# A change to a kernel

A Trainium2 kernel in raw Bass. Each change is traced through the code before it is run; then its result is given, and at the end why.

## The inputs

From the reference program:

~~~python
D_MODEL = 1024
BATCH = 1
SEQ = 1024
DEPTH = 2
DEC_BATCH = 1
DEC_SEQ = 32
PAST_LEN = 2048
CHUNK = 64
EPS = 1e-6
DH = 64
H_A = D_MODEL // (2 * DH)
A_W = H_A * DH
H_I = 8
D_I = 64
K_TOP = 256
QBLK = 64
N_BUCKETS = 32
T5_MAX_DIST = 1024
DK_B = 128
DV_B = 128
H_B = D_MODEL // (2 * DV_B)
B_KW = H_B * DK_B
B_VW = H_B * DV_B
H_C = D_MODEL // DH
C_W = H_C * DH
C_BACK = 8
C_WIN = C_BACK * CHUNK
REL_CLIP = 128
D_FF = ((-(-8 * D_MODEL // 3) + 255) // 256) * 256
N_EVEN = (DEPTH + 1) // 2
N_ODD = DEPTH // 2
EVEN_SIZES = (A_W, A_W, A_W, H_I * D_I, D_I, H_I, B_KW, B_KW, B_VW, B_VW)
EVEN_IN = sum(EVEN_SIZES)
kernel_name = "hybrid_streaming_dsa_hgrn2_chunkband"
F32 = jnp.float32
_drawn_inputs = setup_inputs
def setup_inputs(seed: int = 0) -> dict:
    key = jax.random.key(seed)
    ks = jax.random.split(key, 26)
    def nrm(k, shape, s):
        return jax.random.normal(k, shape, F32) * s
    c_buf = min(C_WIN, PAST_LEN)
    return {
        "x_prompt": nrm(ks[0], (BATCH, SEQ, D_MODEL), 1.0),
        "x_sample": nrm(ks[1], (DEC_BATCH, DEC_SEQ, D_MODEL), 1.0),
        "c_prompt": nrm(ks[2], (BATCH, D_MODEL), 1.0),
        "c_sample": nrm(ks[3], (DEC_BATCH, D_MODEL), 1.0),
        "cache_a_k": nrm(ks[4], (N_EVEN, DEC_BATCH, PAST_LEN, H_A, DH), 1.0),
        "cache_a_v": nrm(ks[5], (N_EVEN, DEC_BATCH, PAST_LEN, H_A, DH), 1.0),
        "cache_a_kidx": nrm(ks[6], (N_EVEN, DEC_BATCH, PAST_LEN, D_I), 1.0),
        "state_b": nrm(ks[7], (N_EVEN, DEC_BATCH, H_B, DK_B, DV_B), 0.5),
        "cache_c_k": nrm(ks[8], (N_ODD, DEC_BATCH, c_buf, H_C, DH), 1.0),
        "cache_c_v": nrm(ks[9], (N_ODD, DEC_BATCH, c_buf, H_C, DH), 1.0),
        "w_ada": nrm(ks[10], (DEPTH, D_MODEL, 6 * D_MODEL), 0.3 * D_MODEL ** -0.5),
        "b_ada": nrm(ks[11], (DEPTH, 6 * D_MODEL), 0.02),
        "norm_mix": 1.0 + nrm(ks[12], (DEPTH, D_MODEL), 0.05),
        "norm_ffn": 1.0 + nrm(ks[13], (DEPTH, D_MODEL), 0.05),
        "norm_final": 1.0 + nrm(ks[14], (D_MODEL,), 0.05),
        "w_in_even": nrm(ks[15], (N_EVEN, D_MODEL, EVEN_IN), D_MODEL ** -0.5),
        "w_out_even": nrm(ks[16], (N_EVEN, A_W + B_VW, D_MODEL), (A_W + B_VW) ** -0.5),
        "t5_table": nrm(ks[17], (N_BUCKETS, H_A), 0.5),
        "lb_logits": nrm(ks[18], (N_EVEN + 1, B_KW), 0.5),
        "norm_b_out": 1.0 + nrm(ks[19], (N_EVEN, B_VW), 0.05),
        "w_in_odd": nrm(ks[20], (N_ODD, D_MODEL, 3 * C_W), D_MODEL ** -0.5),
        "w_out_odd": nrm(ks[21], (N_ODD, C_W, D_MODEL), C_W ** -0.5),
        "rel_table_c": nrm(ks[22], (N_ODD, 2 * REL_CLIP + 1, H_C), 0.5),
        "w_ffn_gate": nrm(ks[23], (DEPTH, D_MODEL, D_FF), D_MODEL ** -0.5),
        "w_ffn_up": nrm(ks[24], (DEPTH, D_MODEL, D_FF), D_MODEL ** -0.5),
        "w_ffn_down": nrm(ks[25], (DEPTH, D_FF, D_MODEL), D_FF ** -0.5),
    }
def setup_inputs(seed=0):
    import zlib
    import numpy as np
    out = dict(_drawn_inputs(seed))
    spreads = {}
    factors = {'cache_a_k': 5.438,
     'cache_a_v': 4.295,
     'cache_a_kidx': 4.522,
     'cache_c_k': 5.286,
     'cache_c_v': 4.239,
     'norm_ffn': 4.753,
     't5_table': 8.0,
     'norm_b_out': 8.0,
     'rel_table_c': 7.034}
    for name, (base, spread) in spreads.items():
        noise = np.random.default_rng([zlib.crc32(name.encode()), seed]).standard_normal(out[name].shape)
        drawn = base * np.exp(spread * noise) if base else spread * noise
        out[name] = __import__('jax').numpy.asarray(drawn.astype(out[name].dtype))
    for name, factor in factors.items():
        out[name] = (out[name] * factor).astype(out[name].dtype)
    return out
~~~

## The kernel

This version passes the check below. Parts that the changes do not touch are left out, as marked.

~~~python
import math
from contextlib import ExitStack
import numpy as np
import concourse.bass as bass
from concourse import mybir
F32 = mybir.dt.float32
I32 = mybir.dt.int32
I16 = mybir.dt.int16
BF16 = mybir.dt.bfloat16
F32R = mybir.dt.float32r
ACT = mybir.ActivationFunctionType
ALU = mybir.AluOpType
AX_X = mybir.AxisListType.X
P = 128
# ... lines 15 to 17 left out
S = 32
N = T + S
# ... lines 20 to 28 left out
CHUNK = 64
# ... lines 30 to 34 left out
MASKED = -1e30
# ... lines 36 to 48 left out
    def sb(self, name, shape, dt=F32):
        return self.stack.enter_context(self.nc.sbuf_tensor(name, shape, dt))
    def ps(self, name, shape, dt=F32):
        return self.stack.enter_context(self.nc.psum_tensor(name, shape, dt))
    def sem(self, name):
        self.sems.append(self.nc.alloc_semaphore(name))
        return self.sems[-1]
# ... lines 56 to 88 left out
BLOCK, HALF, KH = N // 4, N // 2, KD // 2
# ... lines 90 to 103 left out
        self.units = [("out", j, 0, KD) for j in range(KD // 2)] + [("up", f, 0, KD) for f in range(KF)]
# ... lines 105 to 164 left out
        self.place, self.before, held, narrow, wide = [], [], {}, 0, 0
# ... lines 166 to 178 left out
        self.act_no = [sum(self.by_act[:i]) for i in range(len(self.slots))]
# ... lines 180 to 184 left out
QUAD = 4 * KH * HALF
AHEAD = 6
# ... lines 187 to 189 left out
        after = base + 14 * QUAD
# ... lines 191 to 196 left out
class WeightsAhead:
# ... lines 198 to 217 left out
    def split(self, pool, i):
        u, n = divmod(i, 4)
        own = self.raw[u][:, KH * P * n:KH * P * n + KH * P]
        pool.wait_ge(self.w_in[u], 32)
        pool.tensor_copy(self.hi[:, i], own).then_inc(self.w_hi, 1)
        pool.wait_ge(self.w_hi, i + 1)
        pool.tensor_tensor(self.lo[:, i], own, self.hi[:, i].bitcast(F32), ALU.subtract).then_inc(self.w_lo, 1)
    def done(self, pool):
        pool.wait_ge(self.w_lo, AHEAD)
def trunk_phase(nc, io, l, x, c, places, early, next_pair=None, samples_stored=None):
    last = l == 1
    plan = TrunkPlan(last)
    units, events = plan.units, plan.events
# ... lines 231 to 234 left out
    with Tools(nc) as m:
# ... lines 236 to 246 left out
        quad = {q: [at(f"quad{q}_{s}", [P, KH, HALF], F32R, h * QUAD) for s, h in zip(("hi", "lo"), homes[q])] for q in homes}
# ... lines 248 to 281 left out
        out_done, out_added, out_squared, out_summed = (
            m.sem(f"{name}_out_{s}") for s in ("done", "added", "squared", "summed"))
# ... lines 284 to 297 left out
        added, squared, summed, ssq_ready, root, inverse = (
            m.sem(f"{name}_{s}") for s in ("added", "squared", "summed", "ssq", "root", "inverse"))
        scaled, h_hi, h_ready = (m.sem(f"{name}_{s}") for s in ("scaled", "h_hi", "h_ready"))
        pool_summed, spread = m.sem(f"{name}_pool_summed"), m.sem(f"{name}_spread")
        copied, stored = m.sem(f"{name}_copied"), [m.sem(f"{name}_stored{b}") for b in range(3)]
        y_stored = m.sem(f"{name}_y_stored")
        ahead = next_pair(m, base + 11 * QUAD) if next_pair else None
# ... lines 305 to 373 left out
        def sources(eng, b, half):
            ks, cols = slice(KH * half, KH * half + KH), slice(BLOCK * b, BLOCK * b + BLOCK)
# ... lines 376 to 442 left out
        def _(pool):
            def split(u, n, own):
                i = plan.slot_no[u, n]
                hi, lo = slot(u, n)
                width = own.shape[-1]
                if plan.by_act[i]:
                    pool.wait_ge(act_hi, plan.act_no[i] + 1)
                else:
                    slot_free(pool, i)
                    pool.tensor_copy(hi[:, 0:width], own).then_inc(w_hi, 1)
                    pool.wait_ge(w_hi, i + 1 - plan.act_no[i] - AHEAD)
                pool.tensor_tensor(lo[:, 0:width], own, hi[:, 0:width].bitcast(F32), ALU.subtract).then_inc(w_ready, 1)
# ... lines 455 to 704 left out
        def _(act):
# ... lines 706 to 728 left out
            def upper(product, k):
                if product in (M1, M2, B12, M3):
# ... lines 731 to 734 left out
                    for lo, hi, s in HALF_SPANS[h]:
                        own = slice(lo - HALF * h, hi - HALF * h)
                        done = act.activation(quad[product][0][:, k, own], source[product][:, k, own], ACT.Identity,
                                              bias=up_shift[:, first + k, s:s + 1])
# ... lines 739 to 964 left out
        def _(dve):
# ... lines 966 to 1120 left out
            def norm(t):
                dve.wait_ge(root, t + 1)
                dve.reciprocal(rstd[t % 2][:], rstd[t % 2][:]).then_inc(inverse, 1)
                dve.wait_ge(inverse, t + 1)
# ... lines 1125 to 1138 left out
            def token_inverses(t):
                dve.wait_ge(root, t + 1)
                dve.reciprocal(token_root[:, t, :], token_root[:, t, :]).then_inc(inverse, 1)
            def scale(k, t):
                lo, hi = THIRDS[t]
                dve.wait_ge(spread, t + 1)
                dve.scalar_tensor_tensor(out=x[:, k, lo:hi], in0=x[:, k, lo:hi], scalar=gain[:, k:k + 1],
                                         in1=pair[3][:, t % 2, 0:THIRD], op0=ALU.mult, op1=ALU.mult).then_inc(scaled, 1)
            dve.memset(eps[:], EPS).then_inc(eps_set, 1)
            for b in range(4):
                for k in range(KD):
                    cols = slice(BLOCK * b, BLOCK * b + BLOCK)
# ... lines 1151 to 1235 left out
def score_offset(i):
    return P * i * (i + 1) // 2
SAMPLE_KEYS = PAST + S
SAMPLE_AT = score_offset(TILES)
def choosing(m, score, mask_sample_dram, room):
# ... lines 1241 to 1252 left out
    def count_rows(dve, r, compare, bound):
        for j, (p, at, width) in enumerate(rows):
# ... lines 1255 to 1257 left out
            last = dve.tensor_scalar(marks[n % 2][0:p, 0:width], score[0:p, at:at + width], bound(p, j), 0.0, compare,
                                     ALU.add, accum_out=count[0:p, j:j + 1]).then_inc(marked, 1)
        dve.wait_ge(marked, R * (r + 1))
    def choose(dve):
# ... lines 1262 to 1266 left out
        dve.tensor_scalar(keep[:], count[:], float(KTOP), -1.0, ALU.is_ge, ALU.mult).then_inc(kept, 1)
# ... lines 1268 to 1271 left out
        for r in range(31):
# ... lines 1273 to 1277 left out
            dve.tensor_scalar(keep[:], count[:], float(KTOP), -1.0, ALU.is_ge, ALU.mult).then_inc(kept, 1)
# ... lines 1279 to 1285 left out
        dve.tensor_scalar(wanted[:], count[:], -1.0, float(KTOP), ALU.mult, ALU.add).then_inc(kept, 1)
        dve.wait_ge(kept, 33)
        for j, (p, at, width) in enumerate(rows):
# ... lines 1289 to 1291 left out
            dve.tensor_tensor_scan(rank, equal, equal, 0.0, ALU.add, ALU.max).then_inc(matched, 1)
            dve.wait_ge(matched, 4 * j + 2)
            dve.scalar_tensor_tensor(out=equal, in0=rank, scalar=wanted[0:p, j:j + 1], in1=equal,
                                     op0=ALU.is_le, op1=ALU.mult).then_inc(matched, 1)
            dve.wait_ge(matched, 4 * j + 3)
            dve.scalar_tensor_tensor(out=equal, in0=own, scalar=bound(p, j), in1=equal,
                                     op0=ALU.is_gt, op1=ALU.add).then_inc(matched, 1)
            dve.wait_ge(matched, 4 * j + 4)
            dve.tensor_scalar(own, equal, -1.0, -MASKED, ALU.add, ALU.mult).then_inc(masked, 1)
            if j:
                dve.wait_ge(masked, j)
        for i in range(2):
            end = score_offset(i + 1)
            dve.memset(score[:, score_offset(i):end], 0.0).then_inc(masked, 1)
# ... lines 1306 to 1312 left out
FRONT_TOKENS = 2 * P
FRONT_CHUNKS = [KI] + list(range(QI, QI + 4)) + list(range(QB, QB + 8)) + list(range(KA, KA + 4)) + \
    list(range(QA, QA + 4)) + list(range(GB, GB + 4))
ADA_REST = range(ADA_FIRST, ADA_GROUPS)
class FrontPlan:
    def __init__(self):
        pairs = [tuple(FRONT_CHUNKS[n:n + 2]) for n in range(0, Z0_CHUNKS, 2)]
        units = [("z", p) for p in pairs]
        self.units = units[:7] + [("tok", 2), ("tok", 3)] + units[7:] + [("tok", 0), ("tok", 1)]
# ... lines 1322 to 1353 left out
def front_phase(nc, io, moving, low_at, score, c, next_pair):
    plan = FrontPlan()
    units, steps = plan.units, plan.steps
    with Tools(nc) as m:
# ... lines 1358 to 1392 left out
        summed, root, inverse, unit_ready, gain_step = (m.sem(f"f_{x}") for x in ("summed", "root", "inverse", "unit", "gain"))
        modulated, h_hi, h_ready = (m.sem(f"f_{x}") for x in ("modulated", "h_hi", "h_ready"))
        choose, store_mask = choosing(m, score, io["mask_s"], q)
        ahead = next_pair(m, raw_at)
# ... lines 1397 to 1537 left out
        def _(pe):
            def index_unit(n):
                i, rows, pair, src, lo, wide, at = plan.index[n]
                cols = slice(P * i - FRONT_TOKENS, P * i - FRONT_TOKENS + rows)
# ... lines 1542 to 1548 left out
                for hd in range(2):
                    half = slice(DH * hd, DH * hd + DH)
                    keys = past if src == "past" else (ki_low if hd else ki)
# ... lines 1552 to 1554 left out
            def ada_item(what, g):
# ... lines 1556 to 1581 left out
                for j in range(2):
                    for k in range(KD):
                        part = slice(32 * (k % 4), 32 * (k % 4) + 32)
# ... lines 1585 to 1656 left out
        def _(act):
# ... lines 1658 to 1664 left out
            def ada_item(what, g):
# ... lines 1666 to 1670 left out
                elif what == "turn":
                    act.wait_ge(ada_turned, g + 1)
                    modf = c.mod[:].rearrange("p l j k s -> p (l j k) s")
                    for j in range(ADA_GROUP):
                        at = g * ADA_GROUP + j
                        done = act.activation(modf[:, at, :], turn_bank(g)[:, 2 * j:2 * j + 2], ACT.Identity,
                                              bias=c.b_ada[:, at:at + 1])
# ... lines 1678 to 1717 left out
            def roots(t):
                lo, hi = THIRDS[t]
                act.wait_ge(summed, KD * t + KD)
                act.activation(rstd[:, lo:hi], acc[t][:, 0:THIRD], ACT.Sqrt, bias=eps[:, 0:1], scale=1.0 / D).then_inc(root, 1)
# ... lines 1722 to 1775 left out
        def _(dve):
            dve.memset(eps[:], EPS).then_inc(eps_set, 1)
            def odd_squares(t):
                lo, hi = THIRDS[t]
                dve.wait_ge(x_in[t], 32)
                for k in range(1, KD, 2):
# ... lines 1782 to 1784 left out
                    dve.tensor_tensor(stage[n % 3][:], x_of(k)[:, lo:hi], x_of(k)[:, lo:hi], ALU.mult).then_inc(squares[1], 1)
            def inverse_roots(t):
                lo, hi = THIRDS[t]
                dve.wait_ge(root, t + 1)
                dve.reciprocal(rstd[:, lo:hi], rstd[:, lo:hi]).then_inc(inverse, 1)
            def units_of(t):
                lo, hi = THIRDS[t]
                dve.wait_ge(inverse, t + 1)
                for k in range(KD):
                    dve.tensor_tensor(x_of(k)[:, lo:hi], x_of(k)[:, lo:hi], rstd[:, lo:hi], ALU.mult).then_inc(unit_ready, 1)
# ... lines 1795 to 1806 left out
            dve.tensor_scalar(gain, c.mod[:, 0, 1], 1.0, None, ALU.add).then_inc(gain_step, 1)
            dve.wait_ge(gain_step, 1)
            dve.tensor_tensor(gain, gain, c.norms[:, 0].unsqueeze(2).to_broadcast([P, KD, 2]), ALU.mult).then_inc(gain_step, 1)
# ... lines 1810 to 1816 left out
            for t in range(3):
                for k in range(KD):
                    for lo, hi, of in THIRD_SPANS[t]:
                        done = dve.tensor_scalar(x_of(k)[:, lo:hi], x_of(k)[:, lo:hi], gain[:, k, of:of + 1],
                                                 shift[:, k, of:of + 1], ALU.mult, ALU.add)
# ... lines 1822 to 1826 left out
            dve.tensor_scalar(w_index[:, 0:TILES, :], ada_acc[:, 0:HA * TILES].rearrange("p (i h) -> p i h", h=HA),
                              HA ** -0.5, None, ALU.mult)
            dve.tensor_scalar(w_index[0:S, TILES, :], ada_acc[0:S, HA * TILES:HA * TILES + HA], HA ** -0.5, None, ALU.mult
# ... lines 1830 to 1832 left out
            for n, (i, rows, pair, src, lo, wide, at) in enumerate(plan.index):
                dve.wait_ge(relu_ready, n + 1)
                out = score[0:rows, at:at + wide]
                for hd in range(2):
                    by = w_index[0:rows, i, 2 * pair + hd:2 * pair + hd + 1]
                    if pair == hd == 0:
                        dve.tensor_scalar(out, relu[n % 2][0:rows, hd, 0:wide], by, None, ALU.mult).then_inc(scored, 1)
                    else:
                        dve.wait_ge(scored, 2 * n + hd if hd else 2 * first[at] + 2)
                        dve.scalar_tensor_tensor(out=out, in0=relu[n % 2][0:rows, hd, 0:wide], scalar=by, in1=out,
                                                 op0=ALU.mult, op1=ALU.add).then_inc(scored, 1)
                first[at] = n
            dve.wait_ge(scored, 2 * len(plan.index))
            for i in range(2, TILES):
                end = score_offset(i + 1)
                dve.memset(score[0:CHUNK, end - CHUNK:end], OUT_OF_REACH).then_inc(fenced, 1)
            dve.wait_ge(fenced, TILES - 2)
            choose(dve)
class SampleSide:
    def __init__(self, k_past, v_past, past, skew, length, shift, mask_dram):
        self.k_past, self.v_past, self.past = k_past, v_past, past
        self.skew, self.length, self.shift, self.mask_dram = skew, length, shift, mask_dram
        self.keys, self.blocks = past + S, past // P
        self.pieces = [(lo, min(lo + 1024, self.keys)) for lo in range(0, self.keys, 1024)]
        self.quads = [(lo, min(lo + 4, self.blocks)) for lo in range(0, self.blocks, 4)]
class FirstPair:
    def __init__(self, m, name, z, q0, k0, skew, width, at):
        nc = m.nc
        self.at, self.end = at, at + 8 * width + 8 * T
        self.bias = nc.alloc_sbuf_tensor_at(f"{name}_bias0", [P, 2, width], F32, offset=at)
        self.q, self.k = (nc.alloc_sbuf_tensor_at(f"{name}_{x}0", [P, T], F32, offset=at + 8 * width + 4 * T * n)
                          for n, x in enumerate("qk"))
        self.sources = (z[q0][:, 0:T], z[k0][:, 0:T], shifted(skew[0:2], P, width + P - 1, P - 1, width))
        self.landed = m.sem(f"{name}_first")
    def loads(self, sp):
        q, k, bias = self.sources
        sp.dma_start(self.bias[:], bias).then_inc(self.landed, 16)
# ... lines 1870 to 1873 left out
def attention_phase(nc, name, io, z, q0, k0, vt, v0, skew, width, heads, back, mask, side, ident, mix, first, s_stored, early=None, next_weights=None):
    pairs = heads // 2
    keys = [P * min(i + 1, (back or TILES) + 1) for i in range(TILES)]
    units = [(g, i) for g in range(pairs) for i in range(TILES)]
    U = len(units)
    blocks = [keys[i] // P for _, i in units]
    groups = [(2 * n + 3) // 4 for n in blocks]
# ... lines 1881 to 1887 stand in the diff
                turn_no[s - 2, j] = len(by_act)
                by_act.append((s - 2 + j) % 2 == 0)
    G = heads // 4
    quads = side.quads + [(side.blocks, side.blocks + 1)]
    side_turn_no, side_out_no = {}, {}
    for s in range(G + 2):
# ... lines 1894 to 1900 left out
    act_no = [sum(by_act[:n]) for n in range(len(by_act) + 1)]
    last_turn = [turn_no[u, groups[u] - 1] for u in range(U)]
    with Tools(nc) as m:
        def sb(tile, shape):
            if nc.sbuf_base <= first.at < nc.sbuf_base + 4 * math.prod(shape[1:]):
                m.sb(f"{name}_kept_free", [P, (first.end - nc.sbuf_base) // 4])
            return m.sb(tile, shape)
        q, k = [first.q, sb(f"{name}_q1", [P, T])], [first.k, sb(f"{name}_k1", [P, T])]
        v = [sb(f"{name}_v{b}", [P, TILES, P]) for b in range(2)]
        bias = [first.bias, sb(f"{name}_bias1", [P, 2, width])]
        extra_all = sb(f"{name}_extra", [P, 4, T]) if mask is not None else None
# ... lines 1912 to 1918 stand in the diff
        dots = [m.ps(f"{name}_dots{a}", [P, 1024]) for a in range(2)]
        turn = [m.ps(f"{name}_turn{b}", [P, 512]) for b in range(2)]
        out = [m.ps(f"{name}_out{b}", [P, 512]) for b in range(2)]
        s_q = sb(f"{name}_s_q", [P, G, 4, S])
        s_k_new, s_v_new = sb(f"{name}_s_k_new", [P, 2 * G, S]), sb(f"{name}_s_v_new", [S, 256 * G])
        own_sides = G if mask is None else 1
        s_k = [sb(f"{name}_s_k{g}", [P, 2, side.past]) for g in range(own_sides)]
        s_v = [sb(f"{name}_s_v{g}", [P, side.blocks, 256]) for g in range(own_sides)]
        if mask is not None:
# ... lines 1928 to 1930 left out
        s_bias = [sb(f"{name}_s_bias{g}", [P, side.keys]) for g in range(G)]
        s_prob = [] if mask is None else [sb(f"{name}_s_prob", [P, side.keys])]
        s_prob += [prob_all[:, side.keys * b:side.keys * b + side.keys] for b in range(2 - len(s_prob))]
# ... lines 1934 to 1939 left out
        s_k_in, s_v_in, s_bias_in = ([m.sem(f"{name}_s_{x}{g}") for g in range(G)] for x in ("k_in", "v_in", "bias_in"))
        s_mask_in, s_zero, s_masked = m.sem(f"{name}_s_mask_in"), m.sem(f"{name}_s_zero"), m.sem(f"{name}_s_masked")
        s_dots, s_logits, s_top, s_prob_ready, s_out, s_inv_ready, s_scaled = (
            m.sem(f"{name}_s_{x}") for x in ("dots", "logits", "top", "prob", "out", "inv", "scaled"))
        qk_in, bias_in, v_in, stored = ([m.sem(f"{name}_{x}{b}") for b in range(2)] for x in ("qk_in", "bias_in", "v_in", "stored"))
        head = early(m, io) if early else None
# ... lines 1946 to 1952 stand in the diff
                eng.wait_ge(act_copied, act_no[n])
            if n - act_no[n]:
                eng.wait_ge(dve_copied, n - act_no[n])
        def side_store(eng, g, hd):
            heads_of = s_oT[g % 2][:].rearrange("p (c hd n) -> p c hd n", c=2, hd=2)
            eng.dma_start(mix[2 * g:2 * g + 2, DH * hd:DH * hd + DH, T:N].rearrange("c p n -> p c n"), heads_of[:, :, hd, :]
                          ).then_inc(s_stored[g % 2], 16)
        def group_columns(u, j):
            return slice(512 * j, min(512 * j + 512, 2 * keys[units[u][1]]))
        @block.sync
        def _(sp):
            def loads(g):
# ... lines 1965 to 1970 left out
                if g >= 2:
                    sp.wait_ge(logits, 2 * TILES * (g - 1))
                if g:
                    sp.dma_start(bias[b][:], shifted(skew[2 * g:2 * g + 2], P, width + P - 1, P - 1, width)).then_inc(bias_in[b], 16)
                if g >= 2:
                    sp.wait_ge(out_done, TILES * (g - 1))
# ... lines 1977 to 1982 left out
            def side_small_loads():
# ... lines 1984 to 1989 left out
                if side.mask_dram is not None:
                    for j in range(4):
                        sp.dma_start(s_mask[S * j:S * j + S, :], side.mask_dram).then_inc(s_mask_in, 16)
                for g in range(G):
                    for j in range(4):
                        sp.dma_start(s_bias[g][S * j:S * j + S, :],
                                     shifted(side.skew[4 * g + j:4 * g + j + 1], S, side.length, side.shift, side.keys)
# ... lines 1997 to 2002 left out
            if ahead:
                ahead.loads(sp)
            if head:
                head.loads(sp)
            for g in range(pairs):
                if g + 2 < pairs:
                    loads(g + 2)
                if g == pairs - 1:
                    for late in range(own_sides, G):
                        sp.wait_ge(logits, 2 * U)
                        side_loads(late)
                    if head:
                        sp.wait_ge(extra_ready, 2 * U)
                        head.query_load(sp)
                sp.wait_ge(finished, 2 * (g + 1))
                sp.dma_start(mix[g][:, 0:T], oT[g % 2][:]).then_inc(stored[g % 2], 16)
            for b in range(2):
                sp.wait_ge(stored[b], 16 * (pairs // 2))
            if ahead:
                ahead.mix_load(sp)
                ahead.mix_done(sp)
            if head:
                head.loads_done(sp)
            for g in range(G):
                sp.wait_ge(act_copied, act_no[side_out_no[g] + 1])
                side_store(sp, g, 0)
        @block.gpsimd
        def _(pool):
            for hd in range(2):
                pool.memset(s_q[DH * (1 - hd):DH * (2 - hd), :, hd::2, :], 0.0).then_inc(s_zero, 1)
                pool.wait_ge(s_zero, hd + 1)
            def side_masks():
                for g in range(G):
# ... lines 2036 to 2061 stand in the diff
        @block.tensor
        def _(pe):
            def scores(u):
                g, i = units[u]
                b, n = g % 2, keys[i]
                if i == 0 and g:
                    pe.wait_ge(qk_in[b], 32 * ((g + 1) // 2))
                if u and (n > 512 or keys[units[u - 1][1]] > 512):
                    pe.wait_ge(logits, 2 * u)
                elif u >= 2:
                    pe.wait_ge(logits, 2 * (u - 1))
# ... lines 2073 to 2075 left out
                    for hd in range(2):
                        half = slice(DH * hd, DH * hd + DH)
                        last = pe.matmul(dots[hd][:, at_dots(u) + lo:at_dots(u) + hi], q[b][half, P * i:P * i + P],
                                         k[b][half, first + lo:first + hi], start=True, stop=True)
                last.then_inc(dots_done, 1)
            def turns(u, j):
# ... lines 2082 to 2088 stand in the diff
                    hd, own = divmod(c, keys[i])
                    last = pe.transpose(turn[n % 2][:, c - cols.start:c - cols.start + P],
                                        prob[2 * (u % 3) + hd][:, own:own + P], ident[:])
                last.then_inc(turned, 1)
            def values(u):
                g, i = units[u]
# ... lines 2095 to 2098 left out
                if u >= 8 and u % 4 == 0:
                    pe.wait_ge(finished, u // 4 - 1)
                at, bank = P * (u % 4), out[u // 4 % 2]
                for c in range(blocks[u]):
                    for hd in range(2):
                        last = pe.matmul(bank[DH * hd:DH * hd + DH, at:at + P], v[b][:, i + 1 - blocks[u] + c, DH * hd:DH * hd + DH],
                                         probT[u % 2][:, keys[i] * hd + P * c:keys[i] * hd + P * c + P],
                                         start=c == 0, stop=c == blocks[u] - 1)
                last.then_inc(out_done, 1)
            def spread_inverse(quad):
                n = spread_no[quad]
                wait_copies(pe, n - 1)
                pe.wait_ge(inv_ready, 4 * quad + 4)
                for j in range(4):
                    for hd in range(2):
                        col = 2 * (4 * quad + j) + hd
                        last = pe.matmul(turn[n % 2][DH * hd:DH * hd + DH, P * j:P * j + P],
                                         inv[:, col:col + 1].to_broadcast([P, DH]), ident[:], start=True, stop=True)
                last.then_inc(turned, 1)
            def side_scores(g):
# ... lines 2119 to 2121 left out
                for p, (lo, hi) in enumerate(side.pieces):
                    n = len(side.pieces) * g + p
                    pe.wait_ge(logits, 2 * U)
# ... lines 2125 to 2143 left out
            def side_values(g):
# ... lines 2145 to 2148 left out
                else:
                    pe.wait_ge(finished, U // 4 - 1 + g)
# ... lines 2151 to 2165 left out
                pe.transpose(turn[n % 2][0:DH, 0:P], s_o[g % 2][:], ident[:]).then_inc(turned, 1)
            for s in range(U + 3):
                if s < U:
                    scores(s)
                if 0 <= s - 2 < U:
                    for j in range(min(groups[s - 2], 2)):
# ... lines 2172 to 2178 stand in the diff
                        turns(s - 2, j)
            for s in range(G + 2):
                if s < G:
                    side_scores(s)
                if 1 <= s <= G:
# ... lines 2184 to 2189 left out
        def _(dve):
            def logit(u, hd):
                g, i = units[u]
                n, b = keys[i], g % 2
                dve.wait_ge(dots_done, u + 1)
                if mask is not None:
                    dve.wait_ge(extra_ready, 2 * u + hd + 1)
                    add = extra[2 * (u % 2) + hd][:, 0:n]
                else:
                    dve.wait_ge(band_masked, 2 * g + 2)
                    add = bias[b][:, hd, width - n:width]
# ... lines 2201 to 2203 left out
                dve.tensor_tensor_reduce(prob[2 * (u % 3) + hd][:, 0:n], dots[hd][:, at_dots(u):at_dots(u) + n], add, -DH ** -0.5,
                                         3.0e38, ALU.add, ALU.min, least[:, col:col + 1]).then_inc(logits, 1)
            def copy(u, j):
                n = turn_no[u, j]
                cols = group_columns(u, j)
                dve.wait_ge(turned, n + 1)
                if u >= 2:
                    dve.wait_ge(out_done, u - 1)
                dve.tensor_copy(probT[u % 2][:, cols], turn[n % 2][:, 0:cols.stop - cols.start]).then_inc(dve_copied, 1)
            def inverse(u):
                dve.wait_ge(prob_ready, 2 * u + 2)
                dve.reciprocal(inv[:, 2 * u:2 * u + 2], total[:, 2 * u:2 * u + 2]).then_inc(inv_ready, 1)
            def finish(quad):
# ... lines 2217 to 2225 stand in the diff
                if mask is not None:
                    dve.wait_ge(s_masked, G)
                else:
                    dve.wait_ge(s_bias_in[g], 64)
                if g >= 2:
                    dve.wait_ge(turned, side_turn_no[g - 2, len(quads) - 1] + 1)
                else:
                    dve.wait_ge(turned, last_turn[U - 1] + 1)
                for p, (lo, hi) in enumerate(side.pieces):
                    n = len(side.pieces) * g + p
                    dve.wait_ge(s_dots, n + 1)
                    dve.tensor_tensor_reduce(s_prob[g % 2][:, lo:hi], dots[n % 2][:, 0:hi - lo], s_bias[g][:, lo:hi], -DH ** -0.5,
                                             3.0e38, ALU.add, ALU.min, s_least[:, g, p:p + 1]).then_inc(s_logits, 1)
                dve.wait_ge(s_logits, len(side.pieces) * (g + 1))
                dve.tensor_reduce(s_least[:, g, 3:4], s_least[:, g, 0:len(side.pieces)], AX_X, ALU.min).then_inc(s_top, 1)
            def side_copy(g, j):
# ... lines 2242 to 2246 left out
                else:
                    dve.wait_ge(out_done, U)
# ... lines 2249 to 2253 left out
            def side_scale(g):
# ... lines 2255 to 2260 left out
                dve.tensor_scalar(s_o[g % 2][:], out[g % 2][:, 0:DH], s_inv[:, g:g + 1], None, ALU.mult).then_inc(s_scaled, 1)
            for s in range(U + 4):
                own = [j for j in range(groups[s - 2]) if not by_act[turn_no[s - 2, j]]] if 0 <= s - 2 < U else []
                widening = s + 1 < U and keys[units[s][1]] <= 512 < keys[units[s + 1][1]]
                if s < U:
# ... lines 2266 to 2273 stand in the diff
                if s < U and not widening:
                    logit(s, 1)
                for j in own:
                    if j >= 2:
                        copy(s - 2, j)
# ... lines 2279 to 2296 left out
        def _(act):
            def exp(u, hd):
                n, col = keys[units[u][1]], 2 * u + hd
                act.wait_ge(logits, col + 1)
                own = prob[2 * (u % 3) + hd][:, 0:n]
                act.activation(own, own, ACT.Exp, bias=least[:, col:col + 1], scale=-1.0, accum_out=total[:, col:col + 1]
                               ).then_inc(prob_ready, 1)
            def copy(u, j):
                n = turn_no[u, j]
                cols = group_columns(u, j)
                act.wait_ge(turned, n + 1)
                if u >= 2:
                    act.wait_ge(out_done, u - 1)
                act.activation(probT[u % 2][:, cols], turn[n % 2][:, 0:cols.stop - cols.start], ACT.Copy).then_inc(act_copied, 1)
            def copy_spread(quad):
                n = spread_no[quad]
                act.wait_ge(turned, n + 1)
                if quad >= 2:
                    act.wait_ge(finished, quad - 1)
                act.activation(spread[quad % 2][:], turn[n % 2][:], ACT.Copy).then_inc(act_copied, 1)
            def side_exp(g):
                act.wait_ge(s_top, g + 1)
                act.activation(s_prob[g % 2][:], s_prob[g % 2][:], ACT.Exp, bias=s_least[:, g, 3:4], scale=-1.0,
                               accum_out=s_total[:, g:g + 1]).then_inc(s_prob_ready, 1)
            def side_copy(g, j):
# ... lines 2322 to 2326 left out
                else:
                    act.wait_ge(out_done, U)
# ... lines 2329 to 2332 left out
                done.then_inc(act_copied, 1)
            def side_out(g):
# ... lines 2335 to 2338 left out
                act.activation(s_oT[g % 2][:], turn[n % 2][0:DH, 0:P], ACT.Copy).then_inc(act_copied, 1)
                act.wait_ge(act_copied, act_no[n + 1])
                side_store(act, g, 1)
            for s in range(U + 3):
                own = [j for j in range(groups[s - 2]) if by_act[turn_no[s - 2, j]]] if 0 <= s - 2 < U else []
                for j in own:
                    if j < 2:
# ... lines 2346 to 2352 stand in the diff
                for j in own:
                    if j >= 2:
                        copy(s - 2, j)
            for s in range(G + 2):
                if s < G:
                    side_exp(s)
# ... lines 2359 to 2371 left out
ROUND = 3 * P
class RecurrenceHead:
    def __init__(self, m, io, c, score_at):
        nc = self.nc = m.nc
        at, self.io, self.c = nc.sbuf_base, io, c
# ... lines 2377 to 2410 left out
    def bounds(self, dve):
        lbt = self.lbt
        dve.wait_ge(self.lb_steps, 3)
        dve.tensor_tensor(lbt[:, 3, :], lbt[:, 1, :], lbt[:, 2, :], ALU.add).then_inc(self.lb_steps, 1)
# ... lines 2415 to 2417 left out
        dve.tensor_tensor(lbt[:, 1, :], lbt[:, 1, :], lbt[:, 0, :], ALU.mult).then_inc(self.lb_steps, 1)
        dve.wait_ge(self.lb_steps, 6)
        dve.tensor_scalar(lbt[:, 2, :], lbt[:, 1, :], -1.0, 1.0, ALU.mult, ALU.add).then_inc(self.lb_steps, 1)
# ... lines 2421 to 2425 left out
    def decays(self, dve):
        dve.wait_ge(self.f_sig, 1)
        dve.wait_ge(self.lb_steps, 7)
        for hd in range(HB):
            dve.tensor_scalar(self.f[:, hd], self.f[:, hd], self.lbt[:, 2, hd:hd + 1], self.lbt[:, 1, hd:hd + 1],
                              ALU.mult, ALU.add).then_inc(self.f_done, 1)
        dve.wait_ge(self.q_sigmoid, 1)
        dve.tensor_tensor(self.q[:], self.q[:], self.q_sig[:], ALU.mult).then_inc(self.f_done, 1)
    def gains(self, dve):
        c = self.c
        for n in (1, 2, 3):
            dve.tensor_scalar(c.gains[:, n], c.mod[:, n // 2, 3 * (n % 2) + 1], 1.0, None, ALU.add).then_inc(self.gain_step, 1)
# ... lines 2438 to 2450 left out
        for side, first, own, landed in ((self.f, FB, self.f_in, None), (self.q, QB, self.q_in, self.f_in[1])):
# ... lines 2452 to 2467 left out
def recurrence(nc, io, c, head, mix, next_weights, samples_stored):
# ... lines 2469 to 2471 left out
    with Tools(nc) as m:
        own = RecurrenceInputs(m)
# ... lines 2474 to 2490 left out
        r_ready, k_ready, prod_ready, pairs_done, masked = (
            m.sem(f"hg_{x}") for x in ("r", "k", "prod", "pairs", "masked"))
        placed_mid, placed_far, placed_near, placed_late = (m.sem(f"hg_placed_{x}") for x in ("mid", "far", "near", "late"))
        kT_turned, kT_copied, dS_done, out_done, state_ready = (
            m.sem(f"hg_{x}") for x in ("kT_turned", "kT", "dS", "out", "state"))
        squared, root, inverse, o_scaled, o_turned, finished = (
            m.sem(f"hg_{x}") for x in ("squared", "root", "inverse", "o", "o_turned", "finished"))
        stored = m.sem("hg_stored")
        ahead = next_weights(m)
        block = m.block()
        def part(tile, n, pr):
# ... lines 2502 to 2525 left out
        def bank_free(eng, name, p):
# ... lines 2527 to 2542 left out
            else:
                eng.wait_ge(finished, before + 1)
        @block.sync
        def _(sp):
            own.loads(sp, io)
            for n in range(ROUNDS - 1):
                lo = ROUND * n
                sp.wait_ge(finished, 3 * n + 3)
# ... lines 2551 to 2563 left out
            sp.wait_ge(finished, TILES + 1)
# ... lines 2565 to 2569 left out
        def _(pool):
# ... lines 2571 to 2576 left out
            for n in range(ROUNDS):
                for pr in range(2):
                    complement(n, pr)
                for lv in range(LEVELS):
                    if lv:
                        pool.wait_ge(prod_ready, LEVELS * n + lv)
                    for pr in range(2):
                        pool.wait_ge(pairs_done, slot_no(n, lv + 1, pr))
                        own_side = sides(part(k, n, pr), lv, 0)
                        pool.tensor_tensor(own_side, own_side, block_totals(n, lv, pr, 1), ALU.mult).then_inc(k_ready, 1)
# ... lines 2587 to 2590 left out
        def _(dve):
            dve.memset(eps[:], EPS).then_inc(eps_set, 1)
            def rise(n, lv, pr):
                dve.wait_ge(pairs_done, slot_no(n, lv + 1, pr))
                own_side = sides(part(r, n, pr), lv, 1)
                dve.tensor_tensor(own_side, own_side, block_totals(n, lv, pr, 0), ALU.mult).then_inc(r_ready, 1)
            def choose_pairs(n, slot, pr):
# ... lines 2598 to 2602 left out
                mask = masks[:, slot, :].bitcast(I32).unsqueeze(1).to_broadcast([P, 6, 32])
# ... lines 2604 to 2612 left out
            def state_update(p):
# ... lines 2614 to 2617 left out
                dve.wait_ge(out_done, p + 1)
                if t == 0:
                    dve.wait_ge(state_zero, 1)
                for hd in range(HB):
                    dve.scalar_tensor_tensor(out=state[s][:, hd, :], in0=state[s][:, hd, :],
                                             scalar=prod[n % 2][LEVELS - 1][:, hd, j:j + 1],
                                             in1=bank("dS", p)[:, P * hd:P * hd + P],
                                             op0=ALU.mult, op1=ALU.add).then_inc(state_ready, 1)
                if p < TILES:
                    dve.wait_ge(state_ready, HB * (p + 1))
            def inverse_roots(p):
                dve.wait_ge(root, p + 1)
                dve.reciprocal(rstd[:, p, :], rstd[:, p, :]).then_inc(inverse, 1)
            def finish(p):
# ... lines 2632 to 2635 left out
                dve.tensor_tensor(gate[:, :, lo:hi], bank("turn", p)[:].rearrange("p (h n) -> p h n", h=HB)[:, :, 0:hi - lo],
                                  gate[:, :, lo:hi], ALU.mult).then_inc(finished, 1)
            def place_late():
                n = ROUNDS - 1
                dve.wait_ge(out_done, 3 * (n - 1))
# ... lines 2641 to 2645 left out
            for n in range(ROUNDS):
# ... lines 2647 to 2652 left out
                for pr in range(2):
                    heads = slice(2 * pr, 2 * pr + 2)
                    dve.tensor_tensor(part(r, n, pr), q[n][:, heads, :], f[n][:, heads, :], ALU.mult).then_inc(r_ready, 1)
# ... lines 2656 to 2680 left out
        def _(act):
# ... lines 2682 to 2695 left out
            def silus(n):
                width = min(ROUND, N - ROUND * n)
                act.wait_ge(own.q_in[n - 1], 16)
                act.activation(q[n][:, :, 0:width], q[n][:, :, 0:width], ACT.Silu).then_inc(q_done, 1)
            for n in range(1, ROUNDS):
                width = min(ROUND, N - ROUND * n)
                act.wait_ge(own.f_in[n - 1], 16)
                act.activation(f[n][:, :, 0:width], f[n][:, :, 0:width], ACT.Sigmoid).then_inc(f_sig, 1)
# ... lines 2704 to 2719 left out
            def place(n):
                if n >= 2:
                    act.wait_ge(out_done, 3 * (n - 1))
# ... lines 2723 to 2748 left out
            def squares(p):
                act.wait_ge(out_done, p + 1)
# ... lines 2751 to 2756 left out
                act.activation(rstd[:, p, :], rstd[:, p, :], ACT.Sqrt, bias=eps[:, 0:1], scale=1.0 / P).then_inc(root, 1)
            def scaled(p):
                act.wait_ge(inverse, p + 1)
# ... lines 2760 to 2785 left out
        def _(pe):
            def pairs(n, slot, pr):
# ... lines 2788 to 2844 left out
            def values(p):
# ... lines 2846 to 2869 left out
                last.then_inc(out_done, 1)
# ... lines 2871 to 3040 left out
~~~

## The check

Each version is built for the chip and then run in the instruction-level simulator with its race detector on. The run must end, and the outputs must be finite and agree with the reference within bounds. A version can fail by a data race, a semaphore race, a deadlock, NaN or inf, wrong values, a read of memory that it has not written, or a refusal by the build. The simulator fills memory that was never written with NaN and refuses most reads of bytes that still belong to an earlier tile. The race detector takes semaphore waits and drains, with what follows from them, as order. Queue order serves between TensorE's matmuls and transposes, except in the row-tile case below; on another engine it does not order a compute instruction's write after an earlier compute instruction's read, whatever the distance. It also counts as data races, when nothing orders them, two engines on one PSUM bank and 32-partition quadrant, reads included; two matmuls from different row tiles of one tiling mode into one bank and quadrant; and two Pool instructions in which different Q7 cores both read or both write the same 16 partitions, the cores being counted from each operand's start partition. A wait on an engine's compute instruction covers its earlier compute instructions. Most reads of SBUF or PSUM bytes last written under another tensor's name are refused, padding included.

## Change 1, to the kernel above

~~~diff
--- before.py
+++ after.py
@@ -1881,7 +1881,7 @@
     turn_no, spread_no, by_act = {}, {}, []
     for s in range(U + 3):
         for j in range(4):
-            if j == 2 and s >= 3 and (s - 3) % 4 == 3:
+            if mask is not None and j == 2 and s >= 3 and (s - 3) % 4 == 3:
                 spread_no[(s - 3) // 4] = len(by_act)
                 by_act.append(True)
             if 0 <= s - 2 < U and j < groups[s - 2]:
@@ -1912,7 +1912,7 @@
         extra = [extra_all[:, a, :] for a in range(4)] if mask is not None else None
         prob_all = sb(f"{name}_prob", [P, 6 * max(keys)])
         prob = [prob_all[:, max(keys) * a:max(keys) * a + max(keys)] for a in range(6)]
-        spread = [sb(f"{name}_spread{b}", [P, 4 * P]) for b in range(2)]
+        spread = [sb(f"{name}_spread{b}", [P, 4 * P]) for b in range(2)] if mask is not None else None
         probT = [sb(f"{name}_probT{a}", [P, 2 * max(keys)]) for a in range(2)]
         least, total, inv = (sb(f"{name}_{x}", [P, 2 * U]) for x in ("least", "sum", "inv"))
         oT = [sb(f"{name}_oT{b}", [P, T]) for b in range(2)]
@@ -1946,7 +1946,7 @@
         ahead = next_weights(m) if next_weights else None
         band_masked, extra_ready, dots_done, logits = (m.sem(f"{name}_{x}") for x in ("band", "extra", "dots", "logits"))
         prob_ready, turned, act_copied, dve_copied = (m.sem(f"{name}_{x}") for x in ("prob", "turned", "act_copied", "dve_copied"))
-        inv_ready, out_done, finished = (m.sem(f"{name}_{x}") for x in ("inv", "out", "finished"))
+        inv_ready, out_done, finished, weighed = (m.sem(f"{name}_{x}") for x in ("inv", "out", "finished", "weighed"))
         block = m.block()
         def wait_copies(eng, n):
             if act_no[n]:
@@ -2036,26 +2036,42 @@
                     pool.wait_ge(s_mask_in, 64)
                     pool.wait_ge(s_bias_in[g], 64)
                     pool.tensor_tensor(s_bias[g][:], s_bias[g][:], s_mask[:], ALU.add).then_inc(s_masked, 1)
-            for u, (g, i) in enumerate(units):
+            def mask_band(g):
                 b = g % 2
-                if i == 0 and g:
+                if g:
                     pool.wait_ge(bias_in[b], 16 * ((g + 1) // 2))
-                if mask is None:
-                    if i == 0:
-                        pool.memset(bias[b][0:CHUNK, :, width - CHUNK:width], MASKED).then_inc(band_masked, 1)
-                        pool.memset(bias[b][CHUNK:P, :, 0:CHUNK], MASKED).then_inc(band_masked, 1)
-                    continue
+                pool.memset(bias[b][0:CHUNK, :, width - CHUNK:width], MASKED).then_inc(band_masked, 1)
+                pool.memset(bias[b][CHUNK:P, :, 0:CHUNK], MASKED).then_inc(band_masked, 1)
+                pool.wait_ge(band_masked, 2 * g + 2)
+            def weigh(u):
+                n = keys[units[u][1]]
+                pool.wait_ge(inv_ready, u + 1)
                 for hd in range(2):
-                    if u >= 2:
-                        pool.wait_ge(logits, 2 * (u - 2) + hd + 1)
-                    pool.tensor_tensor(extra[2 * (u % 2) + hd][:, 0:keys[i]], bias[b][:, hd, width - keys[i]:width],
-                                       mask[:, score_offset(i):score_offset(i + 1)], ALU.add).then_inc(extra_ready, 1)
-                if u == U // 2:
-                    side_masks()
+                    own = prob[2 * (u % 3) + hd][:, 0:n]
+                    pool.tensor_scalar(own, own, inv[:, 2 * u + hd:2 * u + hd + 1], 1.0, ALU.mult, ALU.mult).then_inc(weighed, 1)
+            if mask is None:
+                mask_band(0)
+                mask_band(1)
+                for u, (g, i) in enumerate(units):
+                    weigh(u)
+                    if i == 3 and 1 <= g < pairs - 1:
+                        pool.wait_ge(weighed, 2 * u + 2)
+                        mask_band(g + 1)
+                    if ahead and i == 5 and g < AHEAD:
+                        ahead.split(pool, g)
+            else:
+                for u, (g, i) in enumerate(units):
+                    b = g % 2
+                    if i == 0 and g:
+                        pool.wait_ge(bias_in[b], 16 * ((g + 1) // 2))
+                    for hd in range(2):
+                        if u >= 2:
+                            pool.wait_ge(logits, 2 * (u - 2) + hd + 1)
+                        pool.tensor_tensor(extra[2 * (u % 2) + hd][:, 0:keys[i]], bias[b][:, hd, width - keys[i]:width],
+                                           mask[:, score_offset(i):score_offset(i + 1)], ALU.add).then_inc(extra_ready, 1)
+                    if u == U // 2:
+                        side_masks()
             if ahead:
-                pool.wait_ge(band_masked, 2 * pairs)
-                for i in range(AHEAD):
-                    ahead.split(pool, i)
                 ahead.done(pool)
         def at_dots(u):
             return 512 * (u % 2) if keys[units[u][1]] <= 512 else 0
@@ -2082,7 +2098,7 @@
                 g, i = units[u]
                 n = turn_no[u, j]
                 cols = group_columns(u, j)
-                pe.wait_ge(prob_ready, 2 * u + (1 if cols.stop <= keys[i] else 2))
+                pe.wait_ge(prob_ready if mask is not None else weighed, 2 * u + (1 if cols.stop <= keys[i] else 2))
                 if n >= 2:
                     wait_copies(pe, n - 1)
                 for c in range(cols.start, cols.stop, P):
@@ -2172,7 +2188,7 @@
                         turns(s - 2, j)
                 if 0 <= s - 3 < U:
                     values(s - 3)
-                    if (s - 3) % 4 == 3:
+                    if mask is not None and (s - 3) % 4 == 3:
                         spread_inverse((s - 3) // 4)
                 if 0 <= s - 2 < U:
                     for j in range(2, groups[s - 2]):
@@ -2217,9 +2233,12 @@
                 g, part = divmod(quad, 2)
                 b = g % 2
                 dve.wait_ge(out_done, 4 * quad + 4)
-                dve.wait_ge(act_copied, act_no[spread_no[quad] + 1])
                 if part == 0 and g >= 2:
                     dve.wait_ge(stored[b], 16 * (g // 2))
+                if mask is None:
+                    dve.tensor_copy(oT[b][:, 512 * part:512 * part + 512], out[quad % 2][:]).then_inc(finished, 1)
+                    return
+                dve.wait_ge(act_copied, act_no[spread_no[quad] + 1])
                 dve.tensor_tensor(oT[b][:, 512 * part:512 * part + 512], out[quad % 2][:], spread[quad % 2][:], ALU.mult
                                   ).then_inc(finished, 1)
             def side_logits(g):
@@ -2266,8 +2285,9 @@
                     logit(s, 0)
                 if widening:
                     logit(s, 1)
-                if 0 <= s - 2 < U:
-                    inverse(s - 2)
+                done = s - (2 if mask is not None else 1)
+                if 0 <= done < U:
+                    inverse(done)
                 for j in own:
                     if j < 2:
                         copy(s - 2, j)
@@ -2346,7 +2366,7 @@
                         copy(s - 2, j)
                 if s < U:
                     exp(s, 0)
-                if s >= 3 and (s - 3) % 4 == 3:
+                if mask is not None and s >= 3 and (s - 3) % 4 == 3:
                     copy_spread((s - 3) // 4)
                 if s < U:
                     exp(s, 1)
~~~

### Trace

1. The hunks in order.
- Plan: `spread_no` slots are made only with a mask. Touches `turn_no`, `by_act`, `act_no`, the `turn` banks.
- `spread` tiles exist only with a mask: 2 × [P, 512] fp32, 4096 bytes less per partition in the unmasked phase.
- New semaphore `weighed`.
- Pool: `mask_band`, `weigh`, and `ahead.split` interleaved with the units. Touches `bias`, `prob`, `inv`, `band_masked`, `bias_in`, `inv_ready`, `weighed`. The masked branch keeps its loop.
- PE: `turns` waits on `weighed` when unmasked, and `spread_inverse` runs only with a mask.
- DVE `finish`: a plain copy from `out` to `oT` when unmasked. The spread wait moves below an early return.
- DVE: `inverse` runs at s-1 instead of s-2 when unmasked.
- ACT: `copy_spread` only with a mask.

2. Masked phase. `turns` still waits `prob_ready`, `done` is s-2, and `finish` swaps only the order of two waits. Does the removal of the six splits in one run hurt it? The old code reached them after `pool.wait_ge(band_masked, 2 * pairs)`, and `band_masked` rises only without a mask, so a masked phase with `ahead` could not have finished before. The masked phase therefore has no `ahead`. In `finish`, both `stored` and `act_copied` still precede the multiply. This phase is unchanged in effect.

3. Unmasked sizes. 16 heads give pairs = 8, U = 64, G = 4. With a window of 512, keys per i are 128, 256, 384, 512, 640, 640, 640, 640, so groups are 1, 1, 2, 2, 3, 3, 3, 3. Turn numbers are assigned per s, then j, with no gap for the spread. PE issues j = 0, 1, then `values`, then j = 2, in the same order. ACT and DVE take their own numbers in rising order. `wait_copies(pe, n - 1)` covers turns 0..n-2, so bank n%2 is free. The counts agree.

4. `weigh(u)`. It waits `inv_ready >= u+1`. `inverse(u)` raises that once per u after `prob_ready >= 2u+2`, so both ACT exponentials of u have completed, along with their accumulators. Pool then rewrites `prob[2*(u%3)+hd]` in place, reading `inv[:, 2u+hd]`. Each `inv` column is written once. PE waits `weighed >= 2u+1` for a group inside the first half, else 2u+2. For u = 4 the groups are columns 0:512, 512:1024 and 1024:1280, with keys = 640: the first waits 9, the others 10. For u = 0 the one group 0:256 waits 2. The read after write is ordered.

5. Who overwrites `prob` next? `logit(u+3)` does, on DVE. Its wait lies in left-out lines 2201-2203. In the passing code PE's transposes read `prob`, so the wait there must reach the last turn of u. That turn has stop 2*keys and now waits `weighed >= 2u+2`, so Pool's access is covered too. In the side part, `s_prob` lies in `prob_all`, and `side_logits` waits `dve.wait_ge(turned, last_turn[U - 1] + 1)`, which implies every `weigh`.

6. Can the earlier `inverse(s-1)` form a cycle? At DVE trip s it waits `prob_ready >= 2s`, i.e. `exp(s-1, 1)`. ACT trip s-1 first copies unit s-3, j < 2, which needs PE trip s-1 to run `turns(s-3)`. That needs `weigh(s-3)`, which needs `inverse(s-3)` in DVE trip s-2, already past. The turn banks need copies of unit s-4, made in trips s-2. `exp(s-1,1)` needs `logit(s-1,1)` from DVE trip s-1. Each dependency points backwards.
First trip: s = 1 runs `logit(1,0)`, then `inverse(0)` waits 2 from ACT trip 0. Middle, s = 20: waits 40; `weigh(17)` needs `inverse(17)` from trip 18. Last: `inverse(63)` is at s = 64, inside `range(U + 4)`. At PE trip 65 `turns(63)` then waits 128. The widening trip (s = 3, next keys 640) puts `logit(3,1)` before `inverse(2)`, which depends on no later item. No cycle.

7. Pool's own blocking waits. Bands 0 and 1 come first; band 1 needs `bias_in[1] >= 16`, from a load the old code also awaited for g = 1, and it waits on no compute for g < 2. At (g, 3) with g = 1..6, Pool runs `mask_band(g+1)`, giving 2..7. For band 2 the SP issues `loads(2)` in its trip 0, with bias gated by `logits >= 16`: group 0 complete, true long before unit 11 is weighed. For band 7, `loads(7)` sits in SP trip 5 after `finished >= 10`, i.e. groups 0..4, and `logits >= 96`, units 0..47. Pool is then at unit 51. `values` of group 4 ends at unit 39, so nothing waits on unit 52. The preceding `v` load of group 6 waits `out_done >= 40`, also met. `16 * ((7+1)//2)` = 64 matches four loads of `bias[1]` (g = 1, 3, 5, 7). DVE's `band_masked >= 2g+2` matches two rises per call.

8. Q7 cores. The second memset starts at partition 64, so cores 0-3 write partitions that cores 4-7 write in `weigh` and `split`. Is each boundary waited? Before a band inside the loop stands `pool.wait_ge(weighed, 2 * u + 2)`, which covers earlier splits too. After the two memsets stands `pool.wait_ge(band_masked, 2 * g + 2)`. The two memsets are on disjoint halves. The opening `s_q` memsets each wait `s_zero`. The Trainium skill's GPSIMD page warns that consecutive Pool instructions are no barrier between cores; these waits supply one.

9. `ahead.split`. At i == 5, g = 0..5, it splits i = 0..5, and `ahead.done` waits 6. The `w_hi` wait of i+1 matches the order. Inputs come from `ahead.loads(sp)`, issued before the SP loop. The lines that place the buffers are left out; moving the splits earlier writes `hi`/`lo` during the units. `ahead` is created inside this phase's memory and its raw loads already overlap the units, and the old splits ran once `band_masked` reached 16, i.e. while group 7 still ran, so `hi`/`lo` are already apart from the pair tiles in use. That argument does not strictly cover tiles whose use ends before group 7, yet `prob`, `v` and `bias` are cyclic and the side tiles live to the end, so no early-dying tile is visible.

10. Removal of the spread. The waits that go with it are PE's `wait_copies` and `inv_ready`, ACT's `turned` and `finished`, and DVE's `act_copied`. `finish` keeps `out_done >= 4*quad+4`, so the four units of the bank are complete. PE reuses the bank at u = 4(quad+2) after `finished >= quad+1`. `oT` reuse keeps the `stored` wait. PSUM to SBUF copy in fp32 on DVE is legal.

11. Operands and space. Pool's `tensor_scalar` is SBUF only, fp32, with a [P,1] pointer and an immediate 1.0; no PSUM. A later tile moves down by 4096 bytes. The helper `sb` recomputes where `kept_free` goes from `nc.sbuf_base`, so `first` stays clear. Tiles such as `s_k` [P,2,512] are themselves 4096 bytes, so growth from a changed gap looks unlikely, but the total cannot be formed.

12. Values. Dividing `prob` by its sum before the product equals scaling the output columns after it; head order is `inv[:, 2u+hd]`, matching `total`. The least trick keeps the sum at or above about 1.

13. No fault found. The riskiest access is Pool's in-place write of `prob`, closed by `weighed` at PE and by the `turned` chain at DVE. The residue is the unseen placement lines and Pool's `tensor_scalar` form. The forecast is a pass.

Verdict before the run: it passes the check (chance of passing: 84 in 100).

### Result

The version passed the check. It also gave the right result on a Trainium2 chip.

## Why change 1 passed

A near version failed with a data race:

~~~text
RaceCondition: Serialization hazard (Pool instruction with Q7 core 0 writing SBUF partitions 64-79 then Pool instruction with Q7 core 4 writing SBUF partitions 64-79): the earlier instruction is Pool instruction #651 and engine Pool is only synchronized with Pool instructions through #649 when the current instruction issues; two Q7 cores both reading, or both writing, the same 16 SBUF partitions at the same time can corrupt data and hang the Pool engine (seen on trn2 hardware). Make the Pool engine wait for the earlier instruction's completion before it issues the current one.
Earlier instruction:
[cut]
~~~

From that version to this one:

~~~diff
--- before.py
+++ after.py
@@ -2043,4 +2043,5 @@
                 pool.memset(bias[b][0:CHUNK, :, width - CHUNK:width], MASKED).then_inc(band_masked, 1)
                 pool.memset(bias[b][CHUNK:P, :, 0:CHUNK], MASKED).then_inc(band_masked, 1)
+                pool.wait_ge(band_masked, 2 * g + 2)
             def weigh(u):
                 n = keys[units[u][1]]
@@ -2055,4 +2056,5 @@
                     weigh(u)
                     if i == 3 and 1 <= g < pairs - 1:
+                        pool.wait_ge(weighed, 2 * u + 2)
                         mask_band(g + 1)
                     if ahead and i == 5 and g < AHEAD:
~~~

The easiest place to break is Pool's band masking. `pool.memset(bias[b][CHUNK:P, ...])` starts at partition 64, so Q7 core 0 writes partitions 64-79. `weigh` writes `prob` from partition 0, so core 4 writes 64-79. The rule comes from the message and the stated check: Pool must wait for the earlier instruction's completion, even though the bytes differ. The GPSIMD page adds that consecutive Pool instructions are no barrier between cores.

The near version lacked `pool.wait_ge(band_masked, 2 * g + 2)`. Its first `weigh` waited `inv_ready`, which through DVE's `logit` implies `band_masked` at 2, band 0's pair. Band 1's memsets were uncovered. That fits the message: synchronized through #649, with #651 likely band 1's second memset and the core 4 write likely `weigh(0)`. The added wait reaches 4 after band 1.

The other added line, `pool.wait_ge(weighed, 2 * u + 2)`, guards the reverse order, `weigh(u)` before the memset of `mask_band(g + 1)`. The `bias_in` wait does not reach that latest `weigh`. Removing this line alone was not run.

The trace in hindsight. The forecast was right. Step 8 decided it: it found both orders of the core overlap and named both waits the near version lacks. Step 9 is false where it says "while group 7 still ran": the old band 7 waited for a load gated by `finished` 10 and `logits` 96, so the splits could start from unit 48, in group 6. Step 9's placement argument and step 5's wait before `logit(u+3)` rested on left-out lines, and step 11 guessed at the space. The pass settles the doubts over those and over Pool's `tensor_scalar` form, for this version; the chip run also gave the right result.

To carry over. When in-place Pool work starting at partition 0 is mixed with Pool memsets starting at partition 64, check for a Pool wait on the earlier instruction's completion in both orders, even when the tiles differ.
